# Regrouping the stick-breaking attention blocks into groups of three, with tile sizes, buffer counts and time windows adjusted to match

A Trainium2 kernel in Tile, reviewed for correctness before it was run.

## The reference

~~~python
import math
import jax, jax.numpy as jnp
from jax import lax
import numpy as np
D_MODEL = 1024
BATCH = 1
SEQ = 1024
DEPTH = 2
N_A = max(1, DEPTH // 2)
N_B = DEPTH - N_A
HGRN_HEADS = 8
HGRN_DK = D_MODEL // HGRN_HEADS
HGRN_DV = D_MODEL // HGRN_HEADS
HGRN_FDIM = HGRN_HEADS * HGRN_DK
HGRN_CHUNK = 16
SB_HEADS = 8
SB_HEAD_DIM = 128
SB_DIM = SB_HEADS * SB_HEAD_DIM
SB_QBLOCK = 128
PEER_HEADS = 4
PEER_NKEYS = 128
PEER_N = PEER_NKEYS * PEER_NKEYS
PEER_DK = 256
PEER_TOPK = 16
PEER_TOKEN_BLOCK = 128
NORM_EPS = 1e-6
kernel_name = 'hgrn2_stickbreak_peer_yoco'
def rms_norm(x, g):
    xf = x.astype(jnp.float32)
    y = xf * lax.rsqrt(jnp.mean(xf * xf, axis=-1, keepdims=True) + NORM_EPS)
    return (y * g.astype(jnp.float32)).astype(x.dtype)
def modulate(xn, shift, scale):
    return xn * (1 + scale[:, None, :]) + shift[:, None, :]
def hgrn2_mixer(xn, w_in, lb, onorm_g, w_out):
    b, s, _ = xn.shape
    nc = s // HGRN_CHUNK
    proj = xn @ w_in
    q, f, i, g = jnp.split(proj, [HGRN_FDIM, 2 * HGRN_FDIM, 2 * HGRN_FDIM + D_MODEL], axis=-1)
    lbf = lb.astype(jnp.float32)
    fgate = lbf + (1 - lbf) * jax.nn.sigmoid(f.astype(jnp.float32))
    log_f = jnp.log(fgate)
    k = 1 - fgate
    q = jax.nn.silu(q.astype(jnp.float32))
    v = i.astype(jnp.float32)
    def to_chunks(t, d):
        return t.reshape(b, nc, HGRN_CHUNK, HGRN_HEADS, d).transpose(1, 0, 3, 2, 4)
    causal = jnp.tril(jnp.ones((HGRN_CHUNK, HGRN_CHUNK), dtype=bool))
    def step(state, inp):
        qc, kc, vc, lfc = inp
        cum = jnp.cumsum(lfc, axis=2)
        last = cum[:, :, -1:, :]
        qd = qc * jnp.exp(cum)
        kd = kc * jnp.exp(-cum)
        scores = jnp.where(causal, jnp.einsum('bhtk,bhsk->bhts', qd, kd), 0.0)
        o = (jnp.einsum('bhts,bhsv->bhtv', scores, vc)
             + jnp.einsum('bhtk,bhkv->bhtv', qd, state))
        new_state = (jnp.exp(last[:, :, 0, :])[..., None] * state
                     + jnp.einsum('bhsk,bhsv->bhkv', kc * jnp.exp(last - cum), vc))
        return new_state, o
    state0 = jnp.zeros((b, HGRN_HEADS, HGRN_DK, HGRN_DV), jnp.float32)
    _, o = lax.scan(step, state0, (to_chunks(q, HGRN_DK), to_chunks(k, HGRN_DK),
                                   to_chunks(v, HGRN_DV), to_chunks(log_f, HGRN_DK)))
    o = o.transpose(1, 0, 3, 2, 4).reshape(b, s, HGRN_HEADS, HGRN_DV)
    o = o * lax.rsqrt(jnp.mean(o * o, axis=-1, keepdims=True) + NORM_EPS)
    o = o.reshape(b, s, D_MODEL) * onorm_g.astype(jnp.float32) * jax.nn.silu(g.astype(jnp.float32))
    return o.astype(xn.dtype) @ w_out
def shared_kv(h, c_act, kv_ada_w, kv_ada_b, kv_norm_g, kv_w):
    b, s, _ = h.shape
    shift, scale = jnp.split(c_act @ kv_ada_w + kv_ada_b, 2, axis=-1)
    hn = modulate(rms_norm(h, kv_norm_g), shift, scale)
    kv = (hn @ kv_w).reshape(b, s, 2, SB_HEADS, SB_HEAD_DIM)
    k = kv[:, :, 0].transpose(0, 2, 1, 3)
    v = kv[:, :, 1].transpose(0, 2, 1, 3)
    return k, v
def stick_breaking_mixer(xn, k_sh, v_sh, w_q, w_out):
    b, s, _ = xn.shape
    nq = s // SB_QBLOCK
    q = (xn @ w_q).reshape(b, s, SB_HEADS, SB_HEAD_DIM).transpose(0, 2, 1, 3) * (1.0 / math.sqrt(SB_HEAD_DIM))
    loc = jnp.arange(SB_QBLOCK)
    tri = (loc[:, None] >= loc[None, :]).astype(jnp.float32)
    outs = []
    for i in range(nq):
        nk = i + 1
        qi = q[:, :, i * SB_QBLOCK:(i + 1) * SB_QBLOCK]
        kb = k_sh[:, :, :nk * SB_QBLOCK].reshape(b, SB_HEADS, nk, SB_QBLOCK, SB_HEAD_DIM)
        vb = v_sh[:, :, :nk * SB_QBLOCK].reshape(b, SB_HEADS, nk, SB_QBLOCK, SB_HEAD_DIM)
        z = jnp.einsum('bhqd,bhnsd->bhqns', qi, kb).astype(jnp.float32)
        s_pos = jnp.arange(nk * SB_QBLOCK).reshape(nk, SB_QBLOCK)
        t_pos = i * SB_QBLOCK + loc
        mask = s_pos[None, :, :] < t_pos[:, None, None]
        log_keep = jnp.where(mask, jax.nn.log_sigmoid(-z), 0.0)
        cs_in = jnp.einsum('bhqnj,js->bhqns', log_keep, tri)
        blk = cs_in[..., 0]
        after = lax.cumsum(blk, axis=3, reverse=True) - blk
        a = jnp.where(mask, jnp.exp(z + cs_in + after[..., None]), 0.0)
        outs.append(jnp.einsum('bhqns,bhnsd->bhqd', a.astype(vb.dtype), vb))
    o = jnp.concatenate(outs, axis=2)
    o = o.transpose(0, 2, 1, 3).reshape(b, s, SB_DIM)
    return o @ w_out
def peer_ffn(xn, w_q, subkeys, u, v):
    b, s, d = xn.shape
    t = b * s
    nb = t // PEER_TOKEN_BLOCK
    xt = xn.reshape(t, d)
    qr = (xt @ w_q).reshape(t, PEER_HEADS, 2, PEER_DK // 2)
    sc = jnp.einsum('thpd,hpnd->thpn', qr, subkeys).astype(jnp.float32)
    s1, i1 = lax.top_k(sc[:, :, 0], PEER_TOPK)
    s2, i2 = lax.top_k(sc[:, :, 1], PEER_TOPK)
    cand = (s1[..., :, None] + s2[..., None, :]).reshape(t, PEER_HEADS, PEER_TOPK * PEER_TOPK)
    best, flat = lax.top_k(cand, PEER_TOPK)
    e1 = jnp.take_along_axis(i1, flat // PEER_TOPK, axis=-1)
    e2 = jnp.take_along_axis(i2, flat % PEER_TOPK, axis=-1)
    experts = (e1 * PEER_NKEYS + e2).reshape(nb, PEER_TOKEN_BLOCK, PEER_HEADS * PEER_TOPK)
    gates = jax.nn.softmax(best, axis=-1).reshape(nb, PEER_TOKEN_BLOCK, PEER_HEADS * PEER_TOPK)
    def block(args):
        xc, ec, gc = args
        hid = jnp.einsum('cd,ced->ce', xc, jnp.take(u, ec, axis=0)).astype(jnp.float32)
        w = (gc * jax.nn.gelu(hid, approximate=False)).astype(xc.dtype)
        return jnp.einsum('ce,ced->cd', w, jnp.take(v, ec, axis=0))
    out = lax.map(block, (xt.reshape(nb, PEER_TOKEN_BLOCK, d), experts, gates))
    return out.reshape(b, s, d)
def setup_inputs(seed: int = 0) -> dict:
    key = jax.random.key(seed)
    ks = jax.random.split(key, 22)
    D = D_MODEL
    def nrm(k, shape, std):
        return jax.random.normal(k, shape, jnp.float32) * std
    return {
        'x': nrm(ks[0], (BATCH, SEQ, D), 1.0),
        'c': nrm(ks[1], (BATCH, D), 1.0),
        'ada_w': nrm(ks[2], (DEPTH, D, 6 * D), 0.5 * D ** -0.5),
        'ada_b': nrm(ks[3], (DEPTH, 6 * D), 0.02),
        'norm_mix_g': 1.0 + nrm(ks[4], (DEPTH, D), 0.02),
        'norm_ffn_g': 1.0 + nrm(ks[5], (DEPTH, D), 0.02),
        'hgrn_w_in': nrm(ks[6], (N_A, D, 2 * HGRN_FDIM + 2 * D), D ** -0.5),
        'hgrn_lb_logits': nrm(ks[7], (N_A + 1, HGRN_FDIM), 0.5),
        'hgrn_onorm_g': 1.0 + nrm(ks[8], (N_A, D), 0.02),
        'hgrn_w_out': nrm(ks[9], (N_A, D, D), D ** -0.5),
        'kv_ada_w': nrm(ks[10], (D, 2 * D), 0.5 * D ** -0.5),
        'kv_ada_b': nrm(ks[11], (2 * D,), 0.02),
        'kv_norm_g': 1.0 + nrm(ks[12], (D,), 0.02),
        'kv_w': nrm(ks[13], (D, 2 * SB_DIM), D ** -0.5),
        'sb_w_q': nrm(ks[14], (N_B, D, SB_DIM), D ** -0.5),
        'sb_w_out': nrm(ks[15], (N_B, SB_DIM, D), SB_DIM ** -0.5),
        'peer_w_q': nrm(ks[16], (DEPTH, D, PEER_HEADS * PEER_DK), D ** -0.5),
        'peer_subkeys': nrm(ks[17], (DEPTH, PEER_HEADS, 2, PEER_NKEYS, PEER_DK // 2), (PEER_DK // 2) ** -0.5),
        'peer_u': nrm(ks[18], (DEPTH, PEER_N, D), D ** -0.5),
        'peer_v': nrm(ks[19], (DEPTH, PEER_N, D), PEER_HEADS ** -0.5),
        'final_norm_g': 1.0 + nrm(ks[20], (D,), 0.02),
    }
def reference(x, c, ada_w, ada_b, norm_mix_g, norm_ffn_g, hgrn_w_in, hgrn_lb_logits,
              hgrn_onorm_g, hgrn_w_out, kv_ada_w, kv_ada_b, kv_norm_g, kv_w, sb_w_q,
              sb_w_out, peer_w_q, peer_subkeys, peer_u, peer_v, final_norm_g):
    c_act = jax.nn.silu(c)
    lb_all = jnp.cumsum(jax.nn.softmax(hgrn_lb_logits.astype(jnp.float32), axis=0), axis=0)
    h = x
    k_sh = None
    v_sh = None
    for l in range(DEPTH):
        mod = c_act @ ada_w[l] + ada_b[l]
        sh1, sc1, g1, sh2, sc2, g2 = jnp.split(mod, 6, axis=-1)
        hn = modulate(rms_norm(h, norm_mix_g[l]), sh1, sc1)
        if l < N_A:
            mix = hgrn2_mixer(hn, hgrn_w_in[l], lb_all[l], hgrn_onorm_g[l], hgrn_w_out[l])
        else:
            mix = stick_breaking_mixer(hn, k_sh, v_sh, sb_w_q[l - N_A], sb_w_out[l - N_A])
        h = h + g1[:, None, :] * mix
        hn = modulate(rms_norm(h, norm_ffn_g[l]), sh2, sc2)
        h = h + g2[:, None, :] * peer_ffn(hn, peer_w_q[l], peer_subkeys[l], peer_u[l], peer_v[l])
        if l == N_A - 1:
            k_sh, v_sh = shared_kv(h, c_act, kv_ada_w, kv_ada_b, kv_norm_g, kv_w)
    return rms_norm(h, final_norm_g)
_drawn_inputs = setup_inputs
def setup_inputs(seed=0):
    import zlib
    import numpy as np
    out = dict(_drawn_inputs(seed))
    spreads = {}
    factors = {'norm_mix_g': 6.387,
     'norm_ffn_g': 37.152,
     'hgrn_lb_logits': 3.934,
     'hgrn_onorm_g': 8.0,
     'kv_ada_b': 6.29,
     'kv_norm_g': 28.028,
     'final_norm_g': 8.099}
    for name, (base, spread) in spreads.items():
        noise = np.random.default_rng([zlib.crc32(name.encode()), seed]).standard_normal(out[name].shape)
        drawn = base * np.exp(spread * noise) if base else spread * noise
        out[name] = __import__('jax').numpy.asarray(drawn.astype(out[name].dtype))
    for name, factor in factors.items():
        out[name] = (out[name] * factor).astype(out[name].dtype)
    return out
~~~

## The kernel before

This version passed the check below.

~~~python
import math
from contextlib import ExitStack, nullcontext
import numpy as np
import concourse.bass as bass
import concourse.tile as tile
from concourse import mybir
from concourse.masks import make_identity
from concourse._compat import with_exitstack
F32 = mybir.dt.float32
BF16 = mybir.dt.bfloat16
I32 = mybir.dt.int32
U32 = mybir.dt.uint32
AF = mybir.ActivationFunctionType
ALU = mybir.AluOpType
PSUM = bass.MemoryType.PSUM
DRAM = bass.MemoryType.DRAM
EPS = 1e-6
G0 = [[0, 1], [2, 3, 4], [5, 6, 7]]
G1 = [[0, 1, 2, 3], [4, 5, 6, 7]]
GH, GMAX = 3, 4
TAIL = 2
PRE = 0
FREE = 1
LEAD, RLEAD = 100, 60
NC = 2
NEG = -3.0e38
T0, PERIOD = 305.0, 207.0
W0 = [(5, 230), (250, T0 + 2 * PERIOD - 25), (T0 + 1.8 * PERIOD, T0 + 5 * PERIOD - 60)]
W1 = [(T0 + 4.7 * PERIOD, T0 + 8.2 * PERIOD), (T0 + 7.9 * PERIOD, T0 + 11.8 * PERIOD)]
@with_exitstack
def tile_model(ctx, tc, x, cin, small, ada, w_in, w_out, kvada, kvw, sbq, sbo, wq, subk, tab0, tab1, out):
    nc = tc.nc
    V, S, G, T = nc.vector, nc.scalar, nc.gpsimd, nc.tensor
    cp = ctx.enter_context(tc.tile_pool(name="cp", bufs=1))
    sp = ctx.enter_context(tc.tile_pool(name="sp", bufs=1))
    bp = ctx.enter_context(tc.tile_pool(name="bp", bufs=1))
    pp = ctx.enter_context(tc.tile_pool(name="pp", bufs=1, space=PSUM))
    dp = ctx.enter_context(tc.tile_pool(name="dp", bufs=1, space=DRAM))
    BUFS = dict(wt=4, h=8, T=2, K=2, g=7, hn2=1, hq=2, gs=1, st=1)
    PBUFS = dict(ps=2, pj=2, po=1, pq=1, va=2)
    seq = [0]
    def unit(tag, shape=(128, 1024)):
        seq[0] += 1
        return bp.tile(list(shape), F32, tag=tag, name=f"{tag}_{seq[0]}", bufs=BUFS[tag])
    spare_half = []
    def half_tile():
        if not spare_half:
            t = unit("g", (128, 2048))
            spare_half.extend([t[:, 0:1024], t[:, 1024:2048]])
        return spare_half.pop(0)
    def ktile():
        return unit("K", (128, 4096))
    def group_tile(n=GMAX):
        t = unit("T", (128, 1024 * GMAX))
        spare = [t[:, 1024 * i:1024 * i + 1024] for i in range(n, GMAX)]
        return t[:, 0:1024 * n].rearrange("p (k t) -> p k t", k=8), spare
    def parts(t):
        return [t[:, 1024 * i:1024 * i + 1024] for i in range(4)]
    def at(t):
        tc.cur_priority = int(20 * t) + 10
    def sm(tag, shape, dt=F32, bufs=2):
        seq[0] += 1
        return sp.tile(list(shape), dt, tag=tag, name=f"{tag}_{seq[0]}", bufs=bufs)
    def bank(tag="ps"):
        seq[0] += 1
        return pp.tile([128, 512], F32, tag=tag, name=f"{tag}_{seq[0]}", bufs=PBUFS[tag])
    last = {}
    def after(key):
        return tc.issue_after(last[key]) if key in last else nullcontext()
    def load(dst, ap):
        last["load"] = nc.sync.dma_start(out=dst, in_=ap).ins
    def hold(ap, places):
        if not places:
            return wload(ap)
        t = places.pop(0)
        load(t, ap)
        return t.rearrange("p (k n) -> p k n", k=8)
    def wload(ap, tag="wt", shape=(128, 8, 128)):
        t = unit(tag, shape)
        load(t if len(shape) == 2 else t.rearrange("p k n -> p (k n)"), ap)
        return t
    crow, trow = unit("wt", (128, 1024))[0:1, :], unit("wt", (128, 1024))[0:1, :]
    nc.sync.dma_start(out=crow, in_=cin)
    sml = cp.tile([128, small.shape[1]], F32, name="sml")
    nc.sync.dma_start(out=sml, in_=small)
    adab = sml[:, 8:104]
    nmg, nfg = sml[:, 104:120], sml[:, 120:136]
    kvg, kvb = sml[:, 136:144], sml[:, 144:160]
    fin = sml[:, 184:192]
    ong, lbl = sml[:, 160:168], sml[:, 168:184]
    ident = cp.tile([128, 128], F32, name="ident")
    make_identity(nc, ident)
    anti = cp.tile([128, 128], F32, name="anti")
    G.memset(anti, 0.0)
    G.affine_select(out=anti, in_=anti, compare_op=ALU.not_equal, fill=1.0, base=-127, pattern=[[1, 128]], channel_multiplier=1)
    ones = cp.tile([128, 128], F32, name="ones")
    G.memset(ones, 1.0)
    nhalf = cp.tile([128, GH, 8], F32, name="nhalf")
    G.memset(nhalf, -0.5)
    iota16 = cp.tile([128, 16], F32, name="iota16")
    G.iota(iota16, pattern=[[1, 16]], base=0, channel_multiplier=0, allow_small_or_imprecise_dtypes=True)
    amask = cp.tile([128, 128], I32, name="amask")
    neg = cp.tile([128, 1], F32, name="neg")
    G.memset(neg, -1.0)
    start = cp.tile([128, GH * 8, 16], BF16, name="start")
    G.memset(start, 0.0)
    G.memset(start[:, :, 0:1], 1.0)
    delta = cp.tile([128, 32], F32, name="delta")
    G.memset(delta, 0.0)
    for i in range(4):
        G.affine_select(out=delta, in_=delta, compare_op=ALU.not_equal, fill=1.0, base=-32 * i, pattern=[[-1, 32]], channel_multiplier=1)
    def zero_where(t, pattern, base, cm, op):
        G.affine_select(out=t, in_=t, compare_op=op, fill=0.0, base=base, pattern=pattern, channel_multiplier=cm)
    mk = []
    for lvl in range(3):
        m = sm("qr", [128, 128 * GMAX], bufs=1)[:, 0:128]
        G.memset(m, 1.0)
        if lvl == 0:
            zero_where(m, [[1, 128]], 0, -1, ALU.is_ge)
            v3 = m.rearrange("p (c j) -> p c j", j=16)
            zero_where(v3, [[-16, 8], [0, 16]], 0, 1, ALU.is_ge)
        else:
            B = 16 << (lvl - 1)
            v3 = m.rearrange("p (c two j) -> p c two j", two=2, j=B)
            G.memset(v3[:, :, 0, :], 0.0)
            z = v3[:, :, 1, :]
            n = 128 // (2 * B)
            zero_where(z, [[-2 * B, n], [0, B]], 0, 1, ALU.is_ge)
            zero_where(z, [[2 * B, n], [0, B]], B - 1, -1, ALU.is_ge)
        mi = cp.tile([128, 128], I32, name=f"mk{lvl}")
        V.tensor_copy(mi, m)
        mk.append(mi)
    m = sm("qr", [128, 128 * GMAX], bufs=1)[:, 0:128]
    G.memset(m, 0.0)
    G.affine_select(out=m, in_=m, compare_op=ALU.is_gt, fill=1.0, base=-127, pattern=[[1, 128]], channel_multiplier=1)
    V.tensor_copy(amask, m)
    NSC = 2
    scTs = []
    for i in range(NSC):
        t = cp.tile([128, 128], F32, name=f"scT{i}")
        G.memset(t, 0.0)
        scTs.append(t)
    hts = [unit("h") for _ in range(8)]
    def row_bcast(col, k0, n, tag):
        ps = bank(tag)
        for k in range(n):
            T.transpose(ps[:, 128 * k:128 * k + 128], col[:, k0 + k:k0 + k + 1].to_broadcast([128, 128]), ident)
        return ps
    S.activation(trow, crow, AF.Tanh, scale=0.5)
    V.scalar_tensor_tensor(crow, trow, 1.0, crow, op0=ALU.add, op1=ALU.mult)
    act_c = unit("hn2")
    for half in range(2):
        c = slice(512 * half, 512 * half + 512)
        ps = bank()
        T.matmul(ps, lhsT=ones[0:1, :], rhs=crow[:, c], start=True, stop=True)
        S.activation(act_c[:, c], ps, AF.Copy, scale=0.5)
    lb = cp.tile([128, 8], F32, name="lb")
    fb = cp.tile([128, 8], F32, name="fb")
    fa = cp.tile([128, 8], F32, name="fa")
    onh = cp.tile([128, 8], F32, name="onh")
    V.tensor_sub(lb, lbl[:, 0:8], lbl[:, 8:16])
    S.activation(lb, lb, AF.Sigmoid)
    V.tensor_scalar(out=fb, in0=lb, scalar1=-0.5, scalar2=0.5, op0=ALU.mult, op1=ALU.add)
    V.tensor_scalar(out=fa, in0=lb, scalar1=0.5, scalar2=0.5, op0=ALU.mult, op1=ALU.add)
    V.tensor_scalar_mul(onh, ong, 0.5)
    modc = [cp.tile([128, 48], F32, name=f"modc{l}") for l in range(2)]
    modk = cp.tile([128, 16], F32, name="modk")
    def mod_cols(dst, src_ap, n, bias, tags):
        acc = sm("macc", [128, 16])
        for g in range(n):
            w = tags[g % len(tags)]
            w = half_tile() if isinstance(w, str) else w
            load(w, src_ap[g])
            V.scalar_tensor_tensor(w, w, 1.0, act_c, op0=ALU.mult, op1=ALU.mult, accum_out=acc[:, g:g + 1])
        V.tensor_add(dst[:, 0:n], acc[:, 0:n], bias)
    LATE = ["half"]
    def mod(l, m, tags):
        mod_cols(modc[l][:, 8 * m:8 * m + 8], ada[l, 8 * m:8 * m + 8], 8, adab[:, 48 * l + 8 * m:48 * l + 8 * m + 8], tags)
    def fold_gain(scale, gain):
        V.scalar_tensor_tensor(scale, scale, 1.0, gain, op0=ALU.add, op1=ALU.mult)
    def mods_mix(l, tags):
        mod(l, 0, tags[:8])
        mod(l, 1, tags[-8:])
        fold_gain(modc[l][:, 8:16], nmg[:, 8 * l:8 * l + 8])
    def mods_ffn(l):
        mod(l, 2, LATE)
        mod(l, 3, LATE)
        mod(l, 4, LATE)
        fold_gain(modc[l][:, 32:40], nfg[:, 8 * l:8 * l + 8])
    def mods_out(l):
        mod(l, 5, LATE)
    def rstd_of(src, scratch, tag):
        n = len(scratch)
        ss = sm(f"ss_{tag}", [128, 2])
        for i, t in enumerate(scratch):
            S.activation(t, src[:, 1024 // n * i:1024 // n * (i + 1)], AF.Square, accum_out=ss[:, i:i + 1])
        r = sm(f"rstd_{tag}", [128, 1])
        if n == 2:
            G.tensor_tensor(out=ss[:, 0:1], in0=ss[:, 0:1], in1=ss[:, 1:2], op=ALU.add)
        G.tensor_scalar(out=r, in0=ss[:, 0:1], scalar1=1.0 / 1024, scalar2=EPS, op0=ALU.mult, op1=ALU.add)
        G.tensor_tensor(out=r, in0=r, in1=nhalf[:, 0, 0:1], op=ALU.pow)
        return r
    def normed(h, dst):
        r = rstd_of(h, [dst], "mix")
        S.activation(dst, h, AF.Copy, scale=r)
        return dst
    def normed_blocks(blocks):
        return [normed(hts[b], t) for b, t in zip(blocks, parts(ktile()))]
    def norm_T(hs, dst, scale, shift, rev=False):
        for half in range(2):
            ps = bank()
            for j in range(4):
                k = 4 * half + j
                if rev:
                    T.matmul(ps[:, 128 * j:128 * j + 128], lhsT=hs[:, 128 * k:128 * k + 128], rhs=anti, start=True, stop=True)
                else:
                    T.transpose(ps[:, 128 * j:128 * j + 128], hs[:, 128 * k:128 * k + 128], ident)
            for j in range(4):
                k = 4 * half + j
                src = ps[:, 128 * j:128 * j + 128]
                if j % 2:
                    last["norm"] = S.activation(dst[:, k, :], src, AF.Identity, scale=scale[:, k:k + 1], bias=shift[:, k:k + 1]).ins
                else:
                    V.tensor_scalar(out=dst[:, k, :], in0=src, scalar1=scale[:, k:k + 1], scalar2=shift[:, k:k + 1], op0=ALU.mult, op1=ALU.add)
    def blk(i):
        return slice(128 * i, 128 * i + 128)
    def mix_row(l, half):
        g = unit("gs", (128, 512))
        S.copy(g, row_bcast(modc[l], 16 + 4 * half, 4, "ps"))
        return g
    def mix_out(oT, blocks, w_ap, l, t0, t1):
        n = len(blocks)
        at(t0)
        for half in range(2):
            at(t0 + (t1 - t0) * half / 2)
            gsb = mix_row(l, half)
            ws = [wload(w_ap[4 * half + c]) for c in range(4)]
            for i, b in enumerate(blocks):
                at(t0 + (t1 - t0) * (half * n + i) / (2 * n))
                ps = bank()
                for c in range(4):
                    for k in range(8):
                        T.matmul(ps[:, blk(c)], lhsT=oT[:, k, blk(i)], rhs=ws[c][:, k, :], start=(k == 0), stop=(k == 7))
                V.tensor_tensor(out=ps, in0=gsb, in1=ps, op=ALU.mult)
                hh = hts[b][:, 512 * half:512 * half + 512]
                V.tensor_tensor(out=hh, in0=hh, in1=ps, op=ALU.add)
    state = unit("st", (128, 8, 128))
    G.memset(state, 0.0)
    R = {}
    sc_i = [0]
    def hgrn_group(blocks, t0, t1):
        at(t0)
        d = t1 - t0
        n = len(blocks)
        hT, _ = group_tile(n)
        for b in blocks:
            if b in G0[0]:
                load(hts[b], x[blk(b), :])
            else:
                with tc.issue_after(last["w_in"]):
                    load(hts[b], x[blk(b), :])
        with after("norm0"):
            hss = normed_blocks(blocks)
        for i, hs in enumerate(hss):
            norm_T(hs, hT[:, :, blk(i)], modc[0][:, 8:16], modc[0][:, 0:8])
        oT, spare = group_tile(n)
        last["w_in"] = last["load"]
        r8 = sm("r8", [128, GH, 8])
        for hd in range(8):
            at(t0 + 0.67 * d * hd / 8)
            hgrn_head(n, hd, hT, oT, r8, [])
            if hd == 3:
                gsb = [mix_row(0, 0)]
            if hd % 4 == 3:
                norm_heads(n, hd // 4, oT, r8)
        last["w_in"] = last["load"]
        mix_route(oT, blocks, gsb, spare, t0 + 0.67 * d, t1)
    def mix_route(oT, blocks, gsb, spare, t0, t1):
        n = len(blocks)
        d = t1 - t0
        when = [t0 + d * (0.2 + 0.8 * i / n) for i in range(n)]
        at(t0)
        hT, spare2 = group_tile(n)
        held = spare + spare2 + parts(ktile())
        early_ws = []
        if blocks == G0[0]:
            work = [hts[7 - i] for i in range(n)]
            early_ws = hts[2:6]
        else:
            p = parts(ktile())
            work = p[:n]
            held += hts[blocks[-1] + 1:] + p[n:]
            early_ws = held[8:]
        ws = []
        def part_mix(half, i):
            b = blocks[i]
            ps = bank()
            for c in range(4):
                for k in range(8):
                    T.matmul(ps[:, blk(c)], lhsT=oT[:, k, blk(i)], rhs=ws[c][:, k, :], start=(k == 0), stop=(k == 7))
            V.tensor_tensor(out=ps, in0=gsb[half], in1=ps, op=ALU.mult)
            hh = hts[b][:, 512 * half:512 * half + 512]
            V.tensor_tensor(out=hh, in0=hh, in1=ps, op=ALU.add)
        early = 1 if len(held) >= 8 else n
        for half in range(2):
            at(t0)
            ws[:] = [hold(w_out[4 * half + c], early_ws if half else []) for c in range(4)]
            if half == 0:
                for i in range(n):
                    part_mix(0, i)
                gsb.append(mix_row(0, 1))
        for i in range(early):
            part_mix(1, i)
        wqs = []
        for j in range(8):
            at(when[0])
            wqs.append(hold(wq[0, j], held))
        skt = wload(subk[0])
        last["wq"] = last["load"]
        for i, b in enumerate(blocks):
            if early <= i + 1 < n:
                at(when[i] + 0.1 * d / n)
                part_mix(1, i + 1)
            at(when[i])
            with after("norm") if i else nullcontext():
                hs = normed(hts[b], work[i])
            norm_T(hs, hT[:, :, blk(i)], modc[0][:, 32:40], modc[0][:, 24:32])
            sc = work[i].rearrange("p (j m) -> p j m", j=8)
            for j in range(8):
                ps = bank("pj")
                for k in range(8):
                    T.matmul(ps[:, 0:128], lhsT=wqs[j][:, k, :], rhs=hT[:, k, blk(i)], start=(k == 0), stop=(k == 7))
                qr = sm("qr", [128, 128 * GMAX], bufs=1)
                S.copy(qr[:, 0:128], ps[:, 0:128])
                ps = bank()
                T.matmul(ps[:, 0:128], lhsT=qr[:, 0:128], rhs=skt[:, j, :], start=True, stop=True)
                c = S.copy(sc[:, j], ps[:, 0:128])
                if i == 0 and j == 7:
                    norm7.append(c.ins)
                if i == 0 and j == FREE:
                    last["norm0"] = c.ins
                    norm00.append(c.ins)
            with after("best") if i else nullcontext():
                best_of(0, b, sc)
            best0.append(last["best"])
    def best_of(l, b, sc):
        eg = sm("eg", [128, 2, 64], bufs=GMAX)
        for j in range(8):
            if j % 2 == 0:
                s, ix = sm("s", [128, 2, 16]), sm("ix", [128, 2, 16], U32)
            top16(s[:, j % 2, :], ix[:, j % 2, :], sc[:, j], sc[:, j])
            if j % 2:
                pick(eg, j // 2, s, ix)
        R[l, b] = route(l, b, eg)
    def norm_heads(n, half, oT, r8):
        r = r8[:, 0:n, 4 * half:4 * half + 4]
        V.tensor_scalar(out=r, in0=r, scalar1=1.0 / 128, scalar2=EPS, op0=ALU.mult, op1=ALU.add)
        G.tensor_tensor(out=r, in0=r, in1=nhalf[:, 0:n, 0:4], op=ALU.pow)
        for i in range(n):
            ps = bank()
            for j in range(4):
                T.transpose(ps[:, blk(j)], r8[:, i, 4 * half + j:4 * half + j + 1].to_broadcast([128, 128]), ident)
            o = oT[:, 4 * half:4 * half + 4, blk(i)]
            last["tail"] = V.tensor_tensor(out=o, in0=o, in1=ps.rearrange("p (a t) -> p a t", a=4), op=ALU.mult).ins
    def hgrn_head(n, hd, hT, oT, r8, tags):
        W = 128 * n
        kt = ktile()
        q1, q2, q3, q0, k0, P, kd, k1, vv, k2 = (kt[:, 128 * GH * i:128 * GH * i + W] for i in range(10))
        thq, thf, thg = q1, q2, q3
        fg, kk, k3, kT = k0, k1, P, P
        gt = oT[:, hd, 0:W]
        sq = k2
        for m in range(4):
            w = wload(w_in[hd, m], tags[m] if m < len(tags) else "wt")
            ps = bank("pj")
            pw = ps[:, 0:W]
            if m != 2:
                for k in range(8):
                    T.matmul(pw, lhsT=w[:, k, :], rhs=hT[:, k, 0:W], start=(k == 0), stop=(k == 7))
            else:
                for i in range(n):
                    for k in range(8):
                        T.matmul(ps[:, blk(i)], lhsT=hT[:, k, blk(i)], rhs=w[:, k, :], start=(k == 0), stop=(k == 7))
            if m == 0:
                S.activation(thf, pw, AF.Tanh, scale=0.5)
                S.activation(fg, thf, AF.Identity, scale=fb[:, hd:hd + 1], bias=fa[:, hd:hd + 1])
                V.tensor_scalar_max(fg, fg, lb[:, hd:hd + 1])
                S.activation(kk, fg, AF.Copy, scale=-0.5, bias=0.5)
                V.tensor_tensor_scan(out=P, data0=start[:, 0:8 * n].rearrange("p c j -> p (c j)"), data1=fg, initial=1.0, op0=ALU.max, op1=ALU.mult)
                V.reciprocal(out=kd, in_=P)
                V.tensor_tensor(out=kd, in0=kd, in1=kk, op=ALU.mult)
            elif m == 1:
                S.activation(thq, pw, AF.Tanh, scale=0.5)
                V.scalar_tensor_tensor(q0, thq, 1.0, pw, op0=ALU.add, op1=ALU.mult)
                V.tensor_tensor(out=q0, in0=q0, in1=P, op=ALU.mult)
            elif m == 2:
                S.copy(vv, pw)
            else:
                S.activation(thg, pw, AF.Tanh, scale=0.5)
                V.scalar_tensor_tensor(gt, thg, 1.0, pw, op0=ALU.add, op1=ALU.mult)
        F = sm("F", [128, 6, GH * 8], bufs=1)
        L32, L64, L128 = sm("L32", [128, GH * 4]), sm("L64", [128, GH * 2]), sm("L128", [128, GH])
        Pc = P.rearrange("p (c two j) -> p c two j", two=2, j=16)
        Le, Lo = Pc[:, :, 0, 15], Pc[:, :, 1, 15]
        a32, a64 = (t.rearrange("p (c two) -> p c two", two=2)[:, 0:m] for t, m in ((L32, 2 * n), (L64, n)))
        G.tensor_tensor(out=L32[:, 0:4 * n], in0=Le, in1=Lo, op=ALU.mult)
        G.tensor_tensor(out=L64[:, 0:2 * n], in0=a32[:, :, 0], in1=a32[:, :, 1], op=ALU.mult)
        G.tensor_tensor(out=L128[:, 0:n], in0=a64[:, :, 0], in1=a64[:, :, 1], op=ALU.mult)
        def fac(i, a):
            return F[:, i, 0:8 * n].rearrange("p (m a c) -> p m a c", a=2, c=a)
        f1, g1, f2, g2, f3, g3 = fac(0, 1), fac(3, 1), fac(1, 2), fac(4, 2), fac(2, 4), fac(5, 4)
        f1w, g1w, f2w, g2w = fac(0, 2), fac(3, 2), fac(1, 4), fac(4, 4)
        G.memset(f1[:, :, 0, 0], 1.0)
        G.tensor_copy(f1[:, :, 1, 0], Le)
        G.tensor_copy(g1[:, :, 0, 0], L32[:, 0:4 * n])
        G.tensor_copy(g1[:, :, 1, 0], Lo)
        for t, tw, g, gw, L, m, c in ((f2, f1w, g2, g1w, a32, 2 * n, 2), (f3, f2w, g3, g2w, a64, n, 4)):
            G.tensor_copy(t[:, :, 0, :], tw[:, :, 0, :])
            G.tensor_tensor(out=t[:, :, 1, :], in0=tw[:, :, 1, :], in1=L[:, :, 0:1].to_broadcast([128, m, c]), op=ALU.mult)
            G.tensor_copy(g[:, :, 1, :], gw[:, :, 1, :])
            G.tensor_tensor(out=g[:, :, 0, :], in0=gw[:, :, 0, :], in1=L[:, :, 1:2].to_broadcast([128, m, c]), op=ALU.mult)
        def scaled(eng, o, i, f):
            r = "p (c j) -> p c j"
            eng.tensor_tensor(out=o.rearrange(r, j=16), in0=i.rearrange(r, j=16), in1=f.to_broadcast([128, 8 * n, 16]), op=ALU.mult)
        scaled(V, k0, kd, P.rearrange("p (c j) -> p c j", j=16)[:, :, 15:16])
        scaled(G, q1, q0, F[:, 0, 0:8 * n, None])
        scaled(G, k1, kd, F[:, 3, 0:8 * n, None])
        scaled(G, q2, q0, F[:, 1, 0:8 * n, None])
        scaled(G, k2, kd, F[:, 4, 0:8 * n, None])
        scaled(G, q3, q0, F[:, 2, 0:8 * n, None])
        scaled(G, k3, kd, F[:, 5, 0:8 * n, None])
        pk = bank()
        for i in range(n):
            T.transpose(pk[:, blk(i)], k3[:, blk(i)], ident)
        S.copy(kT, pk[:, 0:W])
        hp = bank("po")
        po, pss = hp[:, 0:384], hp[:, 384:384 + GH]
        for i in range(n):
            c = blk(i)
            c0 = slice(128 * i, 128 * i + 64)
            c1 = slice(128 * i + 64, 128 * i + 128)
            ps = bank()
            T.matmul(ps[:, 0:128], lhsT=kd[:, c], rhs=q0[:, c], start=True, stop=True)
            T.matmul(ps[:, 128:256], lhsT=k0[:, c], rhs=q0[:, c], start=True, stop=True)
            T.matmul(ps[:, 256:384], lhsT=k1[:, c], rhs=q1[:, c], start=True, stop=True)
            T.matmul(ps[0:64, 384:448], lhsT=k2[:, c0], rhs=q2[:, c1], start=True, stop=True)
            sT = scTs[sc_i[0] % NSC]
            sc_i[0] += 1
            for lvl in range(3):
                V.copy_predicated(sT, mk[lvl], ps[:, 128 * lvl:128 * lvl + 128])
            S.copy(sT[0:64, 64:128], ps[0:64, 384:448])
            T.matmul(po[:, c], lhsT=vv[:, c], rhs=sT, start=True, stop=False)
            T.matmul(po[:, c], lhsT=state[:, hd, :], rhs=q3[:, c], start=False, stop=True)
            pst = bank()[:, 0:128]
            T.matmul(pst, lhsT=kT[:, c], rhs=vv[:, c], start=True, stop=True)
            V.scalar_tensor_tensor(state[:, hd, :], state[:, hd, :], L128[:, i:i + 1], pst, op0=ALU.mult, op1=ALU.add)
        S.activation(sq, po[:, 0:W], AF.Square)
        V.scalar_tensor_tensor(oT[:, hd, 0:W], po[:, 0:W], onh[:, hd:hd + 1], gt, op0=ALU.mult, op1=ALU.mult)
        for i in range(n):
            T.matmul(pss[:, i:i + 1], lhsT=sq[:, blk(i)], rhs=ones[:, 0:1], start=True, stop=True)
        V.tensor_copy(r8[:, 0:n, hd], pss[:, 0:n])
    norm00, norm7, best0 = [], [], []
    def route_group(l, blocks, t0, t1):
        at(t0)
        n = len(blocks)
        skt = wload(subk[l])
        hT, _ = group_tile()
        for i, hs in enumerate(normed_blocks(blocks)):
            norm_T(hs, hT[:, :, blk(i)], modc[l][:, 32:40], modc[l][:, 24:32])
        t = ktile()
        sc = [t[:, 1024 * i:1024 * i + 1024].rearrange("p (j m) -> p j m", j=8) for i in range(n)]
        for j in range(8):
            at(t0 + 0.4 * (t1 - t0) * j / 8)
            w = wload(wq[l, j])
            ps = bank("pj")
            for k in range(8):
                T.matmul(ps[:, 0:128 * n], lhsT=w[:, k, :], rhs=hT[:, k, 0:128 * n], start=(k == 0), stop=(k == 7))
            qr = sm("qr", [128, 128 * GMAX], bufs=1)
            S.copy(qr[:, 0:128 * n], ps[:, 0:128 * n])
            ps = bank()
            for i in range(n):
                T.matmul(ps[:, blk(i)], lhsT=qr[:, blk(i)], rhs=skt[:, j, :], start=True, stop=True)
            for i in range(n):
                S.copy(sc[i][:, j], ps[:, blk(i)])
        for i, b in enumerate(blocks):
            at(t0 + (t1 - t0) * (0.1 + 0.9 * i / n))
            best_of(l, b, sc[i])
    def top16(val, idx, src, work):
        V.max(out=val[:, 0:8], in_=src)
        V.max_index(out=idx[:, 0:8], in_max=val[:, 0:8], in_values=src)
        V.match_replace(out=work, in_to_replace=val[:, 0:8], in_values=src, imm_value=NEG)
        V.max(out=val[:, 8:16], in_=work)
        V.max_index(out=idx[:, 8:16], in_max=val[:, 8:16], in_values=work)
    def pick(eg, h, s, ix):
        cand = sm("cand", [128, 16, 16], bufs=1)
        V.tensor_tensor(out=cand, in0=s[:, 0, :, None].to_broadcast([128, 16, 16]), in1=s[:, 1, None, :].to_broadcast([128, 16, 16]), op=ALU.add)
        src = cand.rearrange("p a b -> p (a b)")
        flat = sm("flat", [128, 16], U32)
        top16(eg[:, 1, 16 * h:16 * h + 16], flat, src, src)
        ixf, hlf = sm("ixf", [128, 2, 16]), sm("hlf", [128, 2, 16])
        V.tensor_copy(ixf, ix)
        hl = sm("hl", [128, 2, 16], U32)
        V.tensor_scalar(out=hl[:, 0], in0=flat, scalar1=4, op0=ALU.logical_shift_right, scalar2=None)
        V.tensor_scalar(out=hl[:, 1], in0=flat, scalar1=15, op0=ALU.bitwise_and, scalar2=None)
        V.tensor_copy(hlf, hl)
        oh = sm("oh", [128, 2, 16, 16], bufs=1)
        V.tensor_tensor(out=oh, in0=hlf[:, :, :, None].to_broadcast([128, 2, 16, 16]), in1=iota16[:, None, None, :].to_broadcast([128, 2, 16, 16]), op=ALU.is_equal)
        V.tensor_tensor(out=oh, in0=oh, in1=ixf[:, :, None, :].to_broadcast([128, 2, 16, 16]), op=ALU.mult)
        e12 = sm("e12", [128, 2, 16])
        V.tensor_reduce(out=e12, in_=oh, axis=mybir.AxisListType.X, op=ALU.add)
        last["best"] = V.scalar_tensor_tensor(eg[:, 0, 16 * h:16 * h + 16], e12[:, 0], 128.0, e12[:, 1], op0=ALU.mult, op1=ALU.add).ins
    def route(l, b, eg):
        best = eg[:, 1, :].rearrange("p (h k) -> p h k", h=4)
        mx = sm("mx", [128, 4])
        V.tensor_copy(mx, best[:, :, 0])
        V.tensor_tensor(out=best, in0=best, in1=mx[:, :, None].to_broadcast([128, 4, 16]), op=ALU.subtract)
        S.activation(best, best, AF.Exp)
        sm4 = sm("sm4", [128, 4])
        V.tensor_reduce(out=sm4, in_=best, axis=mybir.AxisListType.X, op=ALU.add)
        V.reciprocal(out=sm4, in_=sm4)
        V.tensor_tensor(out=best, in0=best, in1=sm4[:, :, None].to_broadcast([128, 4, 16]), op=ALU.mult)
        return eg
    def spread(l, b):
        eg = R[l, b]
        ps = bank("pq")
        p4 = ps[:, 0:128].rearrange("p (a q i) -> p a q i", a=2, q=4)
        for q in range(4):
            for j in range(4):
                T.matmul(p4[32 * j:32 * j + 32, :, q, :], lhsT=ident[:, 32 * q:32 * q + 32], rhs=eg[:, :, 16 * j:16 * j + 16], start=True, stop=True)
        ev = sm("ev", [128, 4, 16], I32)
        V.tensor_copy(ev, p4[:, 0])
        gt = sm("gt", [128, 4, 16])
        V.tensor_copy(gt, p4[:, 1])
        return ev, gt
    hn2s, hqs, idx, gates, finrow, vas = {}, {}, {}, {}, [], {}
    def full_row(col, t):
        for k in (0, 4):
            S.copy(t[:, 128 * k:128 * k + 512], row_bcast(col, k, 4, "pq"))
        return t
    def quarter_rows(col):
        t = sm("bg", [128, 256], bufs=1)
        for k in (0, 4):
            ps = row_bcast(col, k, 4, "pq")
            for c in (k // 2, k // 2 + 1):
                p = slice(32 * c, 32 * c + 32)
                S.copy(t[p, :], ps[p, 256 * (c % 2):256 * (c % 2) + 256])
        return t
    def peer_input(l, b):
        h = hts[b]
        hn2 = unit("hn2")
        r = rstd_of(h, [hn2], "ffn")
        if l + b:
            for half_ in range(2):
                c = slice(512 * half_, 512 * half_ + 512)
                V.scalar_tensor_tensor(hn2[:, c], h[:, c], r, row_bcast(modc[l], 32 + 4 * half_, 4, "pq"), op0=ALU.mult, op1=ALU.mult)
                V.tensor_tensor(out=hn2[:, c], in0=hn2[:, c], in1=row_bcast(modc[l], 24 + 4 * half_, 4, "pq"), op=ALU.add)
        else:
            S.activation(hn2, h, AF.Copy, scale=r)
            G.tensor_tensor(out=hn2, in0=hn2, in1=first_rows[0], op=ALU.mult)
            G.tensor_tensor(out=hn2, in0=hn2, in1=first_rows[1], op=ALU.add)
        hn2s[l, b] = hn2
    def pos(l, b, i):
        return T0 + PERIOD * (8 * l + b + i / 64) - LEAD
    def peer_start(l, b):
        at(pos(l, b, 0) - RLEAD)
        if l == b == 1:
            finrow.append(full_row(fin, unit("st")))
        peer_input(l, b)
        idx[l, b] = spread(l, b)
    def peer_rep(l, b, q):
        at(pos(l, b, 16 * q) - (20 if q else RLEAD))
        hn2 = hn2s[l, b]
        t = unit("hq")
        for j in range(4):
            S.copy(t[32 * j:32 * j + 32, :], hn2[32 * q:32 * q + 32, :])
        hqs[l, b, q] = t
        if b == q == 0:
            gates[l] = quarter_rows(modc[l][:, 40:48])
    def peer_quarter(l, b, q):
        tab = (tab0, tab1)[l]
        hq = hqs.pop((l, b, q))
        ev, gt = idx[l, b]
        h = hts[b]
        va = bank("va")
        for c in range(0, 16, NC):
            at(pos(l, b, 16 * q + c))
            if c % 4 == 0:
                dg = sm("dg", [128, 4, 32])
                V.tensor_tensor(out=dg, in0=delta[:, None, :].to_broadcast([128, 4, 32]), in1=gt[:, q, c:c + 4, None].to_broadcast([128, 4, 32]), op=ALU.mult)
            hid, wt, sel = sm("hid", [128, NC], bufs=4), sm("w", [128, NC], bufs=3), sm("sel", [128, NC, 32], bufs=3)
            ts = []
            for k in range(NC):
                t = unit("g", (128, 2048))
                G.indirect_dma_start(out=t, out_offset=None, in_=tab, in_offset=bass.IndirectOffsetOnAxis(ap=ev[:, q, c + k:c + k + 1], axis=0))
                u = t[:, 0:1024]
                V.scalar_tensor_tensor(u, u, 1.0, hq, op0=ALU.mult, op1=ALU.mult, accum_out=hid[:, k:k + 1])
                ts.append(t)
            S.activation(wt, hid, AF.Gelu)
            for k in range(NC):
                S.activation(sel[:, k, :], dg[:, c % 4 + k, :], AF.Copy, scale=wt[:, k:k + 1])
            for k in range(NC):
                for m in range(4):
                    T.matmul(va[32 * m:32 * m + 32, 0:256], lhsT=sel[:, k, :], rhs=ts[k][:, 1024 + 256 * m:1280 + 256 * m], start=(c + k == 0), stop=(c + k == 15))
        V.tensor_tensor(out=va[:, 0:256], in0=gates[l], in1=va[:, 0:256], op=ALU.mult)
        for m in range(4):
            hh = h[32 * q:32 * q + 32, 256 * m:256 * m + 256]
            V.tensor_tensor(out=hh, in0=hh, in1=va[32 * m:32 * m + 32, 0:256], op=ALU.add)
        if q == 3 and l == 1:
            r = rstd_of(h, [bank("pq"), bank("pq")], "out")
            V.scalar_tensor_tensor(h, h, r, finrow[0], op0=ALU.mult, op1=ALU.mult)
            nc.sync.dma_start(out=out[blk(b), :], in_=h)
    kD = dp.tile([8, 128, 8, 128], F32, name="kD")
    vD = dp.tile([8, 128, 8, 128], F32, name="vD")
    def attn_group(blocks, t0, t1):
        at(t0)
        d = t1 - t0
        n = len(blocks)
        W = 128 * n
        r0 = 7 - blocks[-1]
        old = slice(r0 + n, 8)
        hs = normed_blocks(blocks)
        hT, _ = group_tile()
        for i in range(n):
            norm_T(hs[i], hT[:, :, blk(i)], modc[1][:, 8:16], modc[1][:, 0:8])
        qT, _ = group_tile()
        for j in range(8):
            at(t0 + d * (0.02 + 0.09 * j / 8))
            w = wload(sbq[j])
            ps = bank("pj")
            for k in range(8):
                T.matmul(ps[:, 0:W], lhsT=w[:, k, :], rhs=hT[:, k, 0:W], start=(k == 0), stop=(k == 7))
            S.copy(qT[:, j, 0:W], ps[:, 0:W])
        hT, _ = group_tile()
        for i in range(n):
            norm_T(hs[i], hT[:, :, blk(n - 1 - i)], modk[:, 8:16], modk[:, 0:8], rev=True)
        for hd in range(8):
            at(t0 + d * (0.12 + 0.58 * hd / 8))
            kt = ktile()
            kh, vh, th, st = parts(kt)
            kh, vh = (t.rearrange("p (a t) -> p a t", a=8) for t in (kh, vh))
            for j, t, spill in ((hd, kh, kD), (8 + hd, vh, vD)):
                w = wload(kvw[j])
                if blocks[0] > 0:
                    nc.sync.dma_start(out=t[:, old, :], in_=spill[hd, :, old, :])
                ps = bank("pj")
                if j < 8:
                    for k in range(8):
                        T.matmul(ps[:, 0:W], lhsT=w[:, k, :], rhs=hT[:, k, 0:W], start=(k == 0), stop=(k == 7))
                else:
                    for i in range(n):
                        for k in range(8):
                            T.matmul(ps[:, blk(i)], lhsT=hT[:, k, blk(i)], rhs=w[:, k, :], start=(k == 0), stop=(k == 7))
                S.copy(t[:, r0:r0 + n, :], ps[:, 0:W].rearrange("p (i t) -> p i t", i=n))
                if blocks[-1] < 7:
                    nc.sync.dma_start(out=spill[hd, :, r0:r0 + n, :], in_=t[:, r0:r0 + n, :])
            for i, b in enumerate(blocks):
                attn_head(b, qT[:, hd, blk(i)], kh, vh, th, st)
        mix_out(qT, blocks, sbo, 1, t0 + 0.7 * d, t0 + 0.8 * d)
        route_group(1, blocks, t0 + 0.8 * d, t1)
    def attn_head(b, qT, kh, vh, th, st):
        n = b + 1
        L = 128 * n
        for h0 in range(0, n, 4):
            m = min(4, n - h0)
            ps = bank("pj")
            i0 = 7 - b + h0
            o = ps[:, 0:128 * m]
            T.matmul(o, lhsT=qT, rhs=kh[:, i0:i0 + m, :].rearrange("p a t -> p (a t)"), start=True, stop=True)
            S.activation(th[:, 128 * h0:128 * (h0 + m)], o, AF.Tanh, scale=0.5 / math.sqrt(128.0))
        V.copy_predicated(th[:, 0:128], amask, neg.to_broadcast([128, 128]))
        V.memset(st[:, 0:1], 1.0)
        V.tensor_scalar(out=st[:, 1:L], in0=th[:, 0:L - 1], scalar1=-0.5, scalar2=0.5, op0=ALU.mult, op1=ALU.add)
        V.tensor_tensor_scan(out=st[:, 1:L], data0=st[:, 1:L], data1=ones[:, 0:1].to_broadcast([128, L - 1]), initial=1.0, op0=ALU.mult, op1=ALU.mult)
        V.scalar_tensor_tensor(th[:, :L], th[:, :L], 1.0, st[:, :L], op0=ALU.add, op1=ALU.mult)
        po = bank("po")
        for h0 in range(0, n, 4):
            m = min(4, n - h0)
            ps = bank()
            for j in range(m):
                T.transpose(ps[:, blk(j)], th[:, blk(h0 + j)], ident)
            S.copy(st[:, 128 * h0:128 * (h0 + m)], ps[:, 0:128 * m])
        for j in range(n):
            T.matmul(po[:, 0:128], lhsT=vh[:, 7 - b + j, :], rhs=st[:, blk(j)], start=(j == 0), stop=(j == n - 1))
        S.activation(qT, po[:, 0:128], AF.Copy, scale=0.5)
    def late_mods():
        mods_out(0)
        mod_cols(modk, kvada, 16, kvb, LATE)
        fold_gain(modk[:, 8:16], kvg)
        mods_mix(1, LATE)
        mod(1, 2, LATE)
        for m in range(3, 6 - TAIL):
            mod(1, m, LATE)
    def tail_mods():
        with after("tail"), after("wq"):
            for m in range(6 - TAIL, 6):
                mod(1, m, LATE)
            fold_gain(modc[1][:, 32:40], nfg[:, 8:16])
    at(0)
    mods_mix(0, ["half"] * 8 + hts[2:] + parts(ktile())[:2])
    at(30)
    mods_ffn(0)
    at(60)
    late_mods()
    for grp, w in zip(G0, W0):
        hgrn_group(grp, *w)
        if grp is G0[0]:
            at(240)
            tail_mods()
    at(200)
    t = unit("g", (128, 2048))
    first_rows = [full_row(modc[0][:, c:c + 8], t[:, 1024 * i:1024 * i + 1024]) for i, c in enumerate((32, 24))]
    order = [(l, b) for l in range(2) for b in range(8)]
    with tc.issue_after(norm00[0]):
        peer_start(*order[0])
    peer_rep(*order[0], 0)
    for n, (l, b) in enumerate(order):
        for q in range(4):
            if q < 3:
                peer_rep(l, b, q + 1)
            elif n < 15:
                peer_start(*order[n + 1])
                peer_rep(*order[n + 1], 0)
            peer_quarter(l, b, q)
        for grp, w in zip(G1, W1):
            if l == 0 and grp[-1] == b:
                attn_group(grp, *w)
def chunked(w):
    k, n = w.shape
    return w.reshape(8, 128, n // 128, 128).transpose(2, 1, 0, 3).reshape(n // 128, 128, 1024)
def chunked_cols(w):
    k, n = w.shape
    return w.T.reshape(n // 128, 128, 1024)
def cols(v):
    return v.reshape(-1, 128).T
def layout(x, c, ada_w, ada_b, norm_mix_g, norm_ffn_g, hgrn_w_in, hgrn_lb_logits, hgrn_onorm_g, hgrn_w_out,
           kv_ada_w, kv_ada_b, kv_norm_g, kv_w, sb_w_q, sb_w_out, peer_w_q, peer_subkeys, peer_u, peer_v, final_norm_g):
    small = np.concatenate([cols(c), cols(ada_b), cols(norm_mix_g), cols(norm_ffn_g), cols(kv_norm_g), cols(kv_ada_b),
                            cols(hgrn_onorm_g), cols(hgrn_lb_logits), cols(final_norm_g)], axis=1)
    win = chunked(hgrn_w_in[0]).reshape(4, 8, 128, 1024)[[1, 0, 2, 3]].transpose(1, 0, 2, 3)
    return [
        x.reshape(1024, 1024), c, small, np.stack([chunked_cols(ada_w[0]), chunked_cols(ada_w[1])]), win, chunked(hgrn_w_out[0]),
        chunked_cols(kv_ada_w), chunked(kv_w), chunked(sb_w_q[0]), chunked(sb_w_out[0]),
        np.stack([chunked(peer_w_q[0]), chunked(peer_w_q[1])]),
        peer_subkeys.transpose(0, 4, 1, 2, 3).reshape(2, 128, 1024),
        np.concatenate([peer_u[0], peer_v[0]], axis=1), np.concatenate([peer_u[1], peer_v[1]], axis=1),
    ]
_NAMES = ["x", "c", "small", "ada", "w_in", "w_out", "kvada", "kvw", "sbq", "sbo", "wq", "subk", "tab0", "tab1"]
def build(nc, arrs):
    import concourse.tile as _tile
    feed, args = {}, []
    def put(name, a):
        a = np.ascontiguousarray(a)
        feed[f"in_{name}_dram"] = a
        return nc.dram_tensor(f"in_{name}_dram", a.shape, mybir.dt.from_np(a.dtype), kind="ExternalInput").ap()
    for name, a in zip(_NAMES, arrs):
        if isinstance(a, tuple):
            args.append(tuple(put(f"{name}{i}", p) for i, p in enumerate(a)))
        else:
            args.append(put(name, a))
    args.append(nc.dram_tensor("out_0_dram", (1024, 1024), F32, kind="ExternalOutput").ap())
    with _tile.TileContext(nc, schedule_with_timeline_sim=True) as tc:
        tile_model(tc, *args)
    return feed
def kernel(**inputs):
    import concourse.bacc as _bacc
    from concourse.bass_utils import run_bass_kernel_spmd as _run
    arrs = layout(**{k: np.asarray(v) for k, v in inputs.items()})
    nc = _bacc.Bacc("TRN2", target_bir_lowering=False, num_devices=1)
    feed = build(nc, arrs)
    r = _run(nc, [feed], core_ids=[0])
    return r.results[0]["out_0_dram"].reshape(1, 1024, 1024)
~~~

## The change

The attention layer's query blocks are processed as three groups of three, three and two instead of two groups of four, so that each group can start earlier and overlap more finely with the expert layer. No group now exceeds three blocks, so `GMAX` drops to 3 and the `T` tiles shrink. That space and one gather buffer `g` pay for a third `K` workspace tile. The priority windows `W1` are spread over the new groups.

~~~diff
--- before.py
+++ after.py
@@ -15,19 +15,19 @@
 PSUM = bass.MemoryType.PSUM
 DRAM = bass.MemoryType.DRAM
 EPS = 1e-6
 G0 = [[0, 1], [2, 3, 4], [5, 6, 7]]
-G1 = [[0, 1, 2, 3], [4, 5, 6, 7]]
-GH, GMAX = 3, 4
+G1 = [[0, 1, 2], [3, 4, 5], [6, 7]]
+GH, GMAX = 3, 3
 TAIL = 2
 PRE = 0
 FREE = 1
 LEAD, RLEAD = 100, 60
 NC = 2
 NEG = -3.0e38
 T0, PERIOD = 305.0, 207.0
 W0 = [(5, 230), (250, T0 + 2 * PERIOD - 25), (T0 + 1.8 * PERIOD, T0 + 5 * PERIOD - 60)]
-W1 = [(T0 + 4.7 * PERIOD, T0 + 8.2 * PERIOD), (T0 + 7.9 * PERIOD, T0 + 11.8 * PERIOD)]
+W1 = [(T0 + 4.7 * PERIOD, T0 + 7.7 * PERIOD), (T0 + 7.2 * PERIOD, T0 + 10.7 * PERIOD), (T0 + 9.7 * PERIOD, T0 + 13.6 * PERIOD)]
 @with_exitstack
 def tile_model(ctx, tc, x, cin, small, ada, w_in, w_out, kvada, kvw, sbq, sbo, wq, subk, tab0, tab1, out):
     nc = tc.nc
     V, S, G, T = nc.vector, nc.scalar, nc.gpsimd, nc.tensor
@@ -35,9 +35,9 @@
     sp = ctx.enter_context(tc.tile_pool(name="sp", bufs=1))
     bp = ctx.enter_context(tc.tile_pool(name="bp", bufs=1))
     pp = ctx.enter_context(tc.tile_pool(name="pp", bufs=1, space=PSUM))
     dp = ctx.enter_context(tc.tile_pool(name="dp", bufs=1, space=DRAM))
-    BUFS = dict(wt=4, h=8, T=2, K=2, g=7, hn2=1, hq=2, gs=1, st=1)
+    BUFS = dict(wt=4, h=8, T=2, K=3, g=6, hn2=1, hq=2, gs=1, st=1)
     PBUFS = dict(ps=2, pj=2, po=1, pq=1, va=2)
     seq = [0]
     def unit(tag, shape=(128, 1024)):
         seq[0] += 1
~~~

## The check

The check is the build for the chip, then a run in the instruction-level simulator with its race detector on. The run must end, and the outputs must be finite and agree with the reference within bounds. The ways it can end:

A. it passes
B. a data race: two accesses to the same memory (SBUF, PSUM or DRAM) that nothing orders, a PSUM bank conflict among them
C. a semaphore race: a wait that different increments can meet, or an increment or clear that is not ordered with a wait and can change what the wait sees
D. deadlock or hang: instructions wait on each other for ever, whether the build finds the cycle, the simulator stops, or the run times out
E. NaN or inf turns up in an output or on the way
F. wrong values: finite, but they differ from the reference by more than the check allows
G. a read of memory that was never written or still holds another tile's data, or an access out of bounds
H. the build refuses the kernel: no space, an operand or instruction that the hardware rules do not allow, or a check of the builder such as low-precision accumulation
I. the chip stops the program with an error

## The review, before the run

**Space.** The `bp` pool stays at 186 KiB per partition. `T` goes from 2×16 to 2×12 KiB, `K` from 2×16 to 3×16, and `g` from 7×8 to 6×8. `qr` and `eg` shrink with `GMAX`. This fits if the old version did.

**Attention indexing.** It is safe.
- Blocks [3,4,5] give `r0=2` and `old=5:8`. Blocks [6,7] give `r0=0` and `old=2:8`.
- The earlier groups spill rows 5:8 and 2:5, so every row read back from `kD` and `vD` was written.
- `hT` and `qT` hold 384 columns, and W is at most 384. In `route_group`, `sc` needs at most three parts of a `K` tile.

**`eg` with three slots.** Block 3 of layer 0 must wait for `spread(0,0)`, and `eg(1,3)` must wait for `spread(1,0)`. Both releases come later in the code. The peer chain uses `pq`, `va`, `hn2`, `hq` and `g`, none of which a waiting `best_of` holds. The old version had the same pattern with four slots. There is no cycle here.

**PSUM, races and numerics.** Bank tags and counts are unchanged, Tile derives the ordering, and the arithmetic per block is unchanged. There are no new unwritten reads.

**`GMAX` also feeds the HGRN phase, through `spare`.** `group_tile(n)` returns `range(n, GMAX)` leftover slices, and `mix_route` counts them in `held`. Working out each group:
- **Group [0,1].** `held` is 1+1+4 = 6, so `early = n = 2`. The second-half `ws` live in `hts[2:6]`. Two `wqs` and `skt` take three of the four `wt` slots. Safe.
- **Group [5,6,7].** `held` is 0+0+4+0+1 = 5, so `early = 3`. All `part_mix(1, ·)` come before `skt`. Three `wqs` plus `skt` fill exactly four `wt` slots. Safe.
- **Group [2,3,4].** Before, `held` was 1+1+4+3+1 = 10. `early_ws = held[8:]` gave two places, so two `ws` and `skt` used three `wt` slots. Now `held` is 0+0+4+3+1 = 8. The test `len(held) >= 8` still passes, so `early = 1`, but `early_ws` is empty.

**The doubtful place, group [2,3,4].** With `early_ws` empty, `hold(w_out[4 * half + c], early_ws if half else [])` falls through to `wload` for all four second-half weights. They occupy all four `wt` slots. Only `part_mix(1, 0)` runs early. `part_mix(1, 1)` comes in trip i=0, and `part_mix(1, 2)` not until trip i=1. Every `part_mix` reads all four `ws`, so no `wt` slot frees before `part_mix(1, 2)`.

All eight `wqs` go into `held`. Then `skt = wload(subk[0])` asks for a fifth `wt` tile. It is needed in trip i=0 by `T.matmul(ps[:, 0:128], lhsT=qr[:, 0:128], rhs=skt[:, j, :], ...)`, whose output is a `ps` bank. `part_mix(1, 2)` also takes a `ps` bank, later in the code. Tiles of one tag are first written in code order, so it cannot overtake the i=0 score banks.

The cycle is:
- the `skt` load waits for a `wt` slot;
- the slot waits for `part_mix(1, 2)`;
- `part_mix(1, 2)` waits for its turn at `ps`, behind the score matmul;
- the score matmul waits for `skt`.

Free banks, the third `K` tile and the priorities set by `at()` cannot break this, because it is a slot and order dependency. The scheduler should run out of ready work and report it at build time.

The least trusted place is `early_ws = held[8:]` beside `early = 1 if len(held) >= 8 else n`. It assumes spare places beyond eight.

A 5%, B 1%, C 1%, D 88%, E 0.5%, F 1.5%, G 1%, H 1.5%, I 0.5%

Forecast: D

## The result

The version deadlocked.

~~~text
DeadlockException: Deadlock detected!
Tile F_863_5079 (needed by I-5086, InstMemset from kernel.py::413) is waiting for a slot of tag 'F' of pool 'sp' (bufs=1); all of that tag's slots are held by F_842_4925.
Tile wt_613_3869 (needed by I-3870, InstDMACopy from kernel.py::71) is waiting for a slot of tag 'wt' of pool 'bp' (bufs=4); all of that tag's slots are held by wt_608_3818, wt_609_3820, wt_610_3822, wt_611_3824.
Tile hn2_1774_9708 (needed by I-9710, InstActivation from kernel.py::196) is waiting for a slot of tag 'hn2' of pool 'bp' (bufs=1); all of that tag's slots are held by hn2_1580_8813.
Tile qr_623_3953 (needed by I-3954, InstTensorCopy from kernel.py::334) is waiting for a slot of tag 'qr' of pool 'sp' (bufs=1); all of that tag's slots are held by qr_620_3939.
Tile pj_628_3972 (needed by I-3973, InstMatmult from kernel.py::332) is waiting for a slot of tag 'pj' of pool 'pp' (bufs=2); all of that tag's slots are held by pj_622_3944, pj_625_3958.
Tile hq_1682_9286 (needed by I-9287, InstTensorCopy from kernel.py::575) is waiting for a slot of tag 'hq' of pool 'bp' (bufs=2); all of that tag's slots are held by hq_1590_8864, hq_1636_9075.
If the tiles on a line above must be live at the same time, raise bufs= for their tag or give some of them another tag.
  line 769, in kernel: feed = build(nc, arrs)
  line 761, in build: with _tile.TileContext(nc, schedule_with_timeline_sim=True) as tc:
~~~

## The repair

A later version passed the same check. Against the failing version:

~~~diff
--- before.py
+++ after.py
@@ -283,6 +283,8 @@
         hT, spare2 = group_tile(n)
         held = spare + spare2 + parts(ktile())
         early_ws = []
+        if blocks != G0[2]:
+            held += parts(ktile())
         if blocks == G0[0]:
             work = [hts[7 - i] for i in range(n)]
             early_ws = hts[2:6]
@@ -301,7 +303,7 @@
             V.tensor_tensor(out=ps, in0=gsb[half], in1=ps, op=ALU.mult)
             hh = hts[b][:, 512 * half:512 * half + 512]
             V.tensor_tensor(out=hh, in0=hh, in1=ps, op=ALU.add)
-        early = 1 if len(held) >= 8 else n
+        early = 1 if len(held) > 8 else n
         for half in range(2):
             at(t0)
             ws[:] = [hold(w_out[4 * half + c], early_ws if half else []) for c in range(4)]
@@ -344,7 +346,7 @@
                 best_of(0, b, sc)
             best0.append(last["best"])
     def best_of(l, b, sc):
-        eg = sm("eg", [128, 2, 64], bufs=GMAX)
+        eg = sm("eg", [128, 2, 64], bufs=4)
         for j in range(8):
             if j % 2 == 0:
                 s, ix = sm("s", [128, 2, 16]), sm("ix", [128, 2, 16], U32)
~~~

## Which parts matter

Each of these was run through the same check:

- only the part of the repair at lines 286 to 286 (from `if blocks == G0[0]:`) of the failing version: passed the check
- only the part of the repair at lines 304 to 304 (from `early = 1 if len(held) >= 8 else n`) of the failing version: passed the check
- only the part of the repair at lines 347 to 347 (from `eg = sm("eg", [128, 2, 64], bufs=GMAX)`) of the failing version: deadlocked, as before

## Why

`GMAX` sets more than the attention group size. `group_tile(n)` returns `range(n, GMAX)` leftover slices, and `mix_route` counts them in `held`.

For HGRN group [2,3,4] (n=3), `held` went from 1+1+4+3+1 = 10 to 0+0+4+3+1 = 8. `early = 1 if len(held) >= 8 else n` still gives 1, but `early_ws = held[8:]` is now empty. All four second-half `w_out` weights therefore go to the tag `wt`, which has four slots. Only `part_mix(1, 0)` precedes `skt = wload(subk[0])`, a fifth `wt` tile. `part_mix(1, 2)`, which still reads the four weights, comes in trip i=1.

The tile numbers confirm the place:
- `wt_608` to `wt_611` are those four weights. 612 is the bank of `part_mix(1, 0)`, and the eight `hold(wq[0, j], held)` calls take no number. `wt_613` is therefore `skt`, later in code than its holders.
- `qr_620` and `qr_623` are i=0, j=0 and j=1. `pj_622`, `pj_625` and `pj_628` are j=1, 2 and 3. The score matmul of j=0 needs `skt`, so `qr_620` stays held and `qr` and `pj` back up behind it.
- `F_842` and `F_863` are heads 0 and 1 of group [5,6,7]. The weights of head 0 are `wt` tiles after 613.
- `hn2_1580`, `hq_1590` and `hq_1636` belong to layer 0, block 2, whose experts come from the i=0 scores. `hq_1682` (quarter 2) and `hn2_1774` (block 3) wait on them.

The wait on `wt` is therefore the earliest in code, and the other lines follow from it.

The link that closes the cycle is why `part_mix(1, 2)` did not run and free the weights. Its `ps` bank comes in code after the eight i=0 score banks, which need `skt`. First writes in code order would hold it back, and that fits the absence of any `ps` line in the message. This link is inferred.

The part runs bear on it:
- **Line 304 alone** (`> 8`) makes `early` 3, so every `part_mix(1, ·)` precedes `skt` in code. This removes the demand for a fifth live `wt` tile.
- **Line 286 alone** adds four places. `held` becomes 12 and `early_ws` four, so the second-half weights leave `wt`. This also removes the demand. With it present, line 304 changes nothing for this group, since 12 passes both tests.
- **Line 347 alone** (`eg` back to four slots) deadlocked, as before. It leaves four weights plus `skt` on four slots and leaves the code order as it was.

The last run fits the `wt`/`ps` cycle, which a fourth `eg` slot does not touch. `GMAX` had lowered the `eg` count too, but the first two runs passed with three `eg` slots, so three slots do not by themselves cause a deadlock, and no `eg` tile is named in the message.

Line 286 and line 304 each cure the arrangement alone. Line 347 is neither needed nor enough to end this deadlock.

## On a chip

The build stopped while scheduling, so no program existed to run on a chip. That rests on the tool message; nothing shown tells what a chip would do with such an order.

## The review in hindsight

The forecast was right. The deciding step was following `GMAX` into the HGRN phase and counting `held` as 8 for group [2,3,4]: "The test `len(held) >= 8` still passes, so `early = 1`, but `early_ws` is empty." The tool named the predicted shortage: `wt_613` behind `wt_608` to `wt_611`.

The review also said "Free banks, the third `K` tile and the priorities set by `at()` cannot break this, because it is a slot and order dependency". The runs fit that. The run with only the `eg` line restored kept the same weights, `skt` and bank order, and it deadlocked. The two parts that move the weights out of `wt`, or put their last readers before `skt`, passed. The message names no `ps` tile, so the step through `ps` code order remains an inference.

The paragraph on `eg` closed with "There is no cycle here". The runs with only line 286 and only line 304 kept three `eg` slots and passed, which bears that out.

## What to carry to other kernels

When a shared size constant changes, follow it into every list of leftover space and every `bufs=` that uses it, and recompute each threshold at equality. Here `>= 8` promised one place beyond eight that no longer existed.

Count the live tiles of a tag at the point where one more is requested, and check that the last reader of the holders comes earlier in code or, where it comes later, that it does not wait for the new tile, for example through data, slots, the first-write order of a tag or an order the kernel adds, such as `tc.issue_after`. A tag whose slot count fell in the same change need not share the blame: here the runs with only line 286 and only line 304 passed with three `eg` slots, so try each suspect alone.
